# A change to a kernel

A Trainium2 kernel in raw Bass. Each change is traced through the code before it is run; then its result is given, and at the end why.

## The inputs

From the reference program:

~~~python
D_MODEL = 1024
BATCH = 1
SEQ = 256
DEPTH = 1
N_META = 16
RET_HEADS = 8
RET_QK_DIM = 128
RET_V_DIM = 128
RET_CHUNK = 128
ROPE_BASE = 10000.0
LRU_WIDTH = D_MODEL
LRU_BLOCKS = 4
LRU_BLOCK = LRU_WIDTH // LRU_BLOCKS
CONV_WIDTH = 4
LRU_C = 8.0
FFN_HIDDEN = ((8 * D_MODEL // 3 + 255) // 256) * 256
RET_QK = RET_HEADS * RET_QK_DIM
RET_V = RET_HEADS * RET_V_DIM
IN_COLS = 2 * RET_QK + 2 * RET_V + 2 * LRU_WIDTH + 2 * D_MODEL
NORM_EPS = 1e-6
CHUNK = 64
D_MIX = D_MODEL
D_MLSTM = D_MIX // 2
N_MLSTM_HEADS = 4
DH_MLSTM = D_MLSTM // N_MLSTM_HEADS
CONV_W = 4
D_GMLP = D_MIX - D_MLSTM
N_GMLP_GROUPS = 8
DG_GMLP = D_GMLP // N_GMLP_GROUPS
GMLP_BLOCK = 128
D_IN = 4 * D_MLSTM + 2 * N_MLSTM_HEADS + 2 * D_GMLP
N_EXPERT_GROUPS = 4
EXPERTS_PER_GROUP = 8
N_EXPERTS = N_EXPERT_GROUPS * EXPERTS_PER_GROUP
TOP_K = 2
D_FF_EXPERT = 512
MOE_BLOCK = 128
EPS = 1e-6
_drawn_inputs = setup_inputs
def setup_inputs(seed=0):
    out = dict(first_inputs(seed))
    for name, value in second_inputs(seed + 1).items():
        if name != "x":
            out[name + "_2"] = value
    return out
def setup_inputs(seed=0):
    import zlib
    import numpy as np
    out = dict(_drawn_inputs(seed))
    spreads = {}
    factors = {'lru_ba': 64.0,
     'lru_bx': 44.841,
     'b_igate_2': 64.0,
     'g_mlstm_out_2': 12.014,
     'g_gmlp_v_2': 49.28,
     'b_spatial_2': 64.0,
     'g_gmlp_out_2': 11.611,
     'b_router_group_2': 48.812,
     'b_router_expert_2': 24.703,
     'final_g_2': 8.382,
     'ffn_norm_w': 2.741,
     'norm2_g_2': 7.123}
    for name, (base, spread) in spreads.items():
        noise = np.random.default_rng([zlib.crc32(name.encode()), seed]).standard_normal(out[name].shape)
        drawn = base * np.exp(spread * noise) if base else spread * noise
        out[name] = __import__('jax').numpy.asarray(drawn.astype(out[name].dtype))
    for name, factor in factors.items():
        out[name] = (out[name] * factor).astype(out[name].dtype)
    return out
~~~

## The kernel

This version passes the check below. Parts that the changes do not touch are left out, as marked.

~~~python
from contextlib import ExitStack
import numpy as np
import concourse.bass as bass
from concourse import mybir
F32 = mybir.dt.float32
F32R = mybir.dt.float32r
ALU = mybir.AluOpType
ACT = mybir.ActivationFunctionType
AX = mybir.AxisListType
P = 128
D = 1024
KT = D // P
T = 256
NM = 16
# ... lines 15 to 22 left out
CAP = 64
NFIX = 4
PAIRS = (20, 16)
# ... lines 26 to 32 left out
def tables():
    f = np.float32
    inv = (f(10000.0) ** (-np.arange(0, 128, 2, dtype=f) / f(128))).astype(f)
    ang = (np.arange(TT, dtype=f)[:, None] * inv[None, :]).astype(f)
    cos, sin = np.cos(ang).astype(f), np.sin(ang).astype(f)
    rot = np.zeros((P, 2, TT), f)
    rot[:, 0] = np.concatenate([cos, cos], axis=1).T
    rot[:64, 1], rot[64:, 1] = sin.T, -sin.T
    logg = np.log(1.0 - 2.0 ** (-5.0 - np.arange(H1, dtype=np.float64)))
    d = np.arange(TT)[None, :] - np.arange(P)[:, None]
    dec = np.where(d[:, None, :] >= 0, np.exp(np.maximum(d, 0)[:, None, :] * logg[None, :, None]) * 128 ** -0.5, 0.0)
    tri = (np.arange(T)[None, :] >= np.arange(P)[:, None]).astype(f)
    neg = np.where(tri > 0, 0.0, -1.0e30).astype(f)
    sel = np.zeros((P, 4, P), f)
    for h in range(4):
        sel[h, h, :] = 1.0
    desc = np.zeros((P, 64), f)
    desc[:, 0:32] = np.arange(32, 0, -1)
    desc[:, 32:36] = np.arange(4, 0, -1)
    desc[:, 36] = -0.5
    desc[:, 37:64] = -0.5
    pl = np.zeros((P, 1024), f)
    pl[:, 0:128] = np.arange(P)[None, :] > np.arange(P)[:, None]
    pl[:, 128:256] = 1.0
    own = (np.arange(NE) < NFIX).astype(f)
    pl[:, 256:288] = own
    pl[:, 288:320] = own * CAP * np.arange(NE)
    pl[:, 320:352] = CAP * NFIX - CAP * own
    pl[:, 352:384] = 1.0
    pl[:, 384:896] = np.arange(512)
# ... lines 63 to 69 stand in the diff
    }
class Tally:
    def __init__(self, sem):
        self.sem, self.n = sem, 0
    def up(self):
        self.n += 1
        return 1
SPAN = [(0, NM), (NM, P), (NM + P, P)]
NW = 3
N_YN, N_CH, N_POS = 11, 20, 30
PROJ = [("lru0", (0, 1, 2, 3), (0, 1, 2, 3), "DDDD"), ("lru1", (0, 1, 2, 3), (4, 0, 1, 2), "DDDD"),
# ... lines 81 to 87 left out
        ("bl0", (1, 2), (0, 1), "DD"), ("bl1", (1, 2), (3, 4), "DD"),
        ("br0", (1, 2), (0, 1), "DD"), ("br1", (1, 2), (3, 4), "DD"),
        ("wo0", (1, 2), (0, 1), "DD"), ("wo1", (1, 2), (3, 4), "DD")]
PAIRED = {"wo0", "o20"}
COLUMNS = {"lru0", "lru1", "q0", "q1", "k0", "k1", "lg0", "lg1"}
for _j in range(7):
    if _j < 6:
        PROJ.append((f"g{_j}", (1, 2), (0, 1), "AA"))
    if _j == 5:
        PROJ.append((f"up{_j}", (1, 2), (2, 3), "DD"))
    if _j:
        PROJ.append((f"dn{_j - 1}", (1, 2), (), "--"))
    if _j < 5:
        PROJ.append((f"up{_j}", (1, 2), (2, 3), "DD"))
PROJ += [("qk0", (1, 2), (0, 1), "AD"), ("qk1", (1, 2), (3, 4), "AD"),
         ("ug", (1, 2), (0, 1), "AA"), ("vg", (1, 2), (3, 4), "AA"),
         ("vm", (1, 2), (0, 1), "AA"), ("so", (1, 2), (3, 4), "AA"),
         ("o20", (1, 2), (0, 1), "DD"), ("o21", (1, 2), (3, 4), "DD")]
# ... lines 106 to 127 left out
def build(nc, io, out):
    with ExitStack() as ctx:
        def sb(name, shape, dt=F32):
            return ctx.enter_context(nc.sbuf_tensor(name, shape, dt))
        def sem(name):
            return ctx.enter_context(nc.semaphore(name))
# ... lines 134 to 145 left out
        psum = [ctx.enter_context(nc.psum_tensor(f"pb{i}", [P, 512], F32)) for i in range(8)]
        with ExitStack() as cut:
            def sbr(name, shape):
                return cut.enter_context(nc.sbuf_tensor(name, shape, F32R))
# ... lines 150 to 152 left out
            st = cut.enter_context(nc.sbuf_tensor("st", [P, 4, 512], F32))
# ... lines 154 to 159 left out
        c1 = sb("c1", [P, 16])
        eid = sb("eid", [1, 40], mybir.dt.int32)
        live = sb("live", [1, 40], mybir.dt.int32)
        flag = sb("flag", [P, 1], mybir.dt.int32)
# ... lines 164 to 168 left out
        X = reg(0, 2048, 2)
# ... lines 170 to 203 left out
        XH = flat(al)[:, 0:2048].rearrange("p (a k q) -> p a k q", a=2, k=KT)
        XL = flat(bh).rearrange("p (a k q) -> p a k q", a=2, k=KT)
        XN = reg(5, 2048, 2).rearrange("p a (k q) -> p a k q", k=KT)
        X8 = X.rearrange("p a (q k) -> p a k q", k=KT)
        U, ONE, OWN, OWN64, START, ONE32, IOTA, ABOVE = (tab[:, a:b] for a, b in (
# ... lines 209 to 214 left out
        def prods(i):
            return st[:, i - 1, :]
        col, cuts, PAGE = {}, [], []
        for page, names in enumerate((ROWS0, ROWS1, ROWS2)):
            PAGE.append(sum(n for _, _, _, n in cuts))
            at = 0
            for name, n in names:
                col[name] = PAGE[page] + at
                cuts.append((name, page, at, n))
                at += n
        assert PAGE == [0, 8, P]
        n_page2 = at
# ... lines 227 to 235 left out
        s_desc, s_x, s_par, s_lru, s_c, s_dec = (sem(n) for n in ("d_desc", "d_x", "d_par", "d_lru", "d_c", "d_dec"))
        s_spa, s_c2, s_c3, s_out, s_fg = (sem(n) for n in ("d_spa", "d_c2", "d_c3", "d_out", "d_final_g"))
        s_ring = [sem(f"d_ring{i}") for i in range(NS + 5)]
        s_xc, s_first, s_mix = [sem("d_x_left"), sem("d_x_right")], [sem(f"d_first{i}") for i in range(4)], sem("d_mix")
        s_rots = sem("rot_scaled")
        s_part, s_parT, s_lpad, s_spl, s_spa_ = (sem(n) for n in ("par_turned", "par_columns", "lru_pad", "splus", "splus_act"))
        s_sq, s_nv, s_np, s_xs, s_nt, s_nh, s_nl = (sem(n) for n in (
            "squares", "mean", "rstd", "x_scaled", "x_turned", "x_hi", "x_lo"))
        s_hi, s_lo, s_mm = sem("w_hi"), sem("w_lo"), sem("w_products")
        s_ea, s_ev = sem("out_by_act"), sem("out_by_dve")
        s_conv, s_gm, s_gate = (sem(n) for n in ("conv", "gate_products", "gates"))
        s_rbc, s_rbt, s_rb = (sem(n) for n in ("scales_wide", "scales_turned", "scales_rows"))
        s_sa, s_sc, s_sqr = sem("scan_act"), sem("scan_dve"), sem("scan_sqrt")
        s_qk = sem("qkT")
        s_hs, s_hd, s_ho, s_hc = (sem(n) for n in ("head_scores", "head_decayed", "head_out", "head_copied"))
        s_zg, s_zm, s_zh, s_zl = (sem(n) for n in ("z_gelu", "z_product", "z_hi", "z_lo"))
        s_on, s_op, s_og = sem("o_mean"), sem("o_rstd"), sem("o_gated")
        s_gt, s_gh, s_gl = sem("go_turned"), sem("go_hi"), sem("go_lo")
        s_m, s_mt, s_mh, s_ml = sem("mixed"), sem("mixed_turned"), sem("mixed_hi"), sem("mixed_lo")
        s_ft, s_fh, s_fl, s_h2 = (sem(n) for n in ("hidden_turned", "hidden_hi", "hidden_lo", "residual"))
        s_f1, s_f1a, s_f1p = sem("final_dve"), sem("final_squares"), sem("final_rstd")
        s_dn, s_xh, s_xl = sem("down_half"), sem("x_normed_hi"), sem("x_normed_lo")
        s_w8h, s_w8l, s_gif, s_gia = sem("if_hi"), sem("if_lo"), sem("if_products"), sem("if_copied")
        s_qt, s_qc, s_cq, s_cs = sem("qk_turned"), sem("qk_copied"), sem("qk_conv"), sem("qk_silu")
        s_ra, s_rd, s_rc, s_rr = sem("rows_act"), sem("rows_dve"), sem("rows_turned"), sem("rows_columns")
        s_wt, s_ws = sem("ws_turned"), sem("ws_masked")
        s_ms, s_md, s_me, s_mo, s_my = (sem(n) for n in ("m_scores", "m_weights", "m_exp", "m_out", "m_scaled"))
        s_vs, s_vn, s_vp, s_sp, s_gy = (sem(n) for n in ("vg_squares", "vg_dve", "vg_rstd", "spatial", "gated"))
        s_y, s_yp, s_yt, s_yh, s_yl = (sem(n) for n in ("y_dve", "y_rstd", "y_turned", "y_hi", "y_lo"))
        s_one = sem("ones")
        s_lg, s_rt_d, s_rt_a, s_rk = sem("logits"), sem("route_dve"), sem("route_act"), sem("ranks")
        s_sel, s_gx, s_xga, s_xgd = sem("selected"), sem("gathered"), sem("gather_act"), sem("gather_dve")
        s_ch, s_sg, s_hp, s_htp, s_ht = (sem(n) for n in ("chunk_used", "silu", "hidden", "hid_turned", "hidT"))
# ... lines 269 to 274 stand in the diff
        assert N0 == len(PROJ)
        parts = []
        for i, (_, _, kn, _, n) in enumerate(chunks):
            if NAMES[i] in COLUMNS:
                parts.append([(i, b, KT, P) for b in range(4)])
                continue
            step = 1024 // n if n < 1024 else 1
            ks = list(range(0, kn, step))
            if i >= N0 - 2:
                ks = ks[2:] + ks[:2]
            parts.append([(i, k, min(step, kn - k), n) for k in ks])
# ... lines 286 to 290 left out
        for i in range(N0):
# ... lines 292 to 295 left out
            elif i == 0 or NAMES[i - 1] not in PAIRED:
# ... lines 297 to 299 left out
        for c, (p, *_) in enumerate(pieces):
# ... lines 301 to 305 left out
            elif c == PIECES[p][-1] and banks:
# ... lines 307 to 329 left out
            return slots[m % 8]
        def slot_view(s):
            if s < NS:
                return ring[:, s, :].rearrange("p (j n) -> p j n", j=2)
            if s == NS + 2:
                return R[:, 1:5:3, 0:2048]
            if s == NS + 4:
                return R[:, 3:10:6, 0:2048]
            if s == NS + 3:
# ... lines 339 to 345 stand in the diff
            v = slot_view(chunk_slot(m))
            if m % 6 < 4:
                return v[:, kk // 4, kk % 4 * 512:kk % 4 * 512 + 512]
            return v[:, kk // 2, kk % 2 * 1024:kk % 2 * 1024 + 1024]
        def chunk_here(m, NQ):
            s = chunk_slot(m)
            dense = len([i for i in range(1, N0) if i % NS == s]) if s < NS else 0
            loads = sum(2 if halves(x // 6, NQ) else 1 for x in range(m + 1) if chunk_slot(x) == s)
            return s_ring[s], 16 * dense + 16 * loads
# ... lines 355 to 380 left out
        def sync(e):
# ... lines 382 to 390 left out
            for name, page, at, n in cuts[1::2]:
                e.dma_start(prow[page][at:at + n, :], par_rows(name)).then_inc(s_par, 16)
# ... lines 393 to 399 left out
            def fixed(m, NQ):
                if not halves(m // 6, NQ):
# ... lines 402 to 406 left out
                for j in range(2):
                    v = w[2 * p + j].rearrange("(p k) n -> p k n", k=per)[:, k0:k0 + kn, :]
                    e.dma_start(chunk_view(m)[:, j], v).then_inc(s_ring[chunk_slot(m)], 16)
            e.wait_ge(s_lo, PIECES[N0 - 3][-1] + 1)
            fixed(0, PAIRS[0])
            e.wait_ge(s_y, N_YN)
            fixed(1, PAIRS[0])
            fixed(2, PAIRS[0])
            e.wait_ge(s_lo, PIECES[N0 - 2][-1] + 1)
            fixed(3, PAIRS[0])
            e.wait_ge(s_lo, PIECES[N0 - 1][-1] + 1)
            fixed(4, PAIRS[0])
# ... lines 419 to 423 left out
            def experts(NQ, ms):
                which, used = [None, None], [None, None]
                for m in ms:
                    e.wait_ge(s_ch, m - 7)
# ... lines 428 to 437 left out
                    if halves(p, NQ):
                        for j in range(2):
                            v = w[bass.ds(which[j], 1)].rearrange("a (p k) n -> p (a k) n", k=per)[:, k0:k0 + kn, :]
                            e.dma_start(chunk_view(m)[:, j], v, cond=used[j] == 1, cond_hint=True).then_inc(
# ... lines 442 to 447 left out
            def last(NQ):
                e.wait_ge(s_ch, 6 * (NQ - 2))
                e.dma_start(fg, io["final_g_2"].rearrange("(a n) -> a n", a=1).partition_broadcast(P)[:, 0, :]).then_inc(s_fg, 16)
                for i in range(2):
                    e.wait_ge(s_ln, 7 + i)
                    e.dma_start(out[0, i * P:(i + 1) * P, :], X[:, i, :]).then_inc(s_out, 16)
                e.wait_ge(s_out, 32)
            experts(PAIRS[1], range(8, 6 * COMMON))
            e.wait_ge(s_cf, 2)
# ... lines 457 to 463 left out
        def gpsimd(e):
# ... lines 465 to 509 left out
            e.dma_start(c40, io["blocks"]).then_inc(s_c3, 16)
# ... lines 511 to 515 left out
        def tensor(e):
# ... lines 517 to 541 left out
            def columns(name, q, x):
                c, b = pieces_of(name)[q], PROJ[NAMES.index(name)][2][q]
                a, at = (0, 0) if name[0] == "k" or name[:3] == "lru" else (NM, 256 * (q % 2) if name[0] == "q" else 0)
# ... lines 545 to 558 left out
            def norm_turn():
                for k in range(KT):
# ... lines 561 to 566 left out
                    at = 0
# ... lines 568 to 698 left out
            def x_turn(name, j0, banks):
                for i in (1, 2):
                    e.wait_ge(*OUT[name, i])
                turn4(banks[0], X, j0).then_inc(s_nt, 2)
                turn4(banks[1], X, j0 + 2).then_inc(s_nt, 2)
# ... lines 704 to 774 left out
            turn4(2, X, 0).then_inc(s_nt, 2)
            turn4(6, X, 2).then_inc(s_nt, 2)
            e.wait_ge(s_h2, 4)
            turn4(5, X, 4).then_inc(s_nt, 2)
            turn4(7, X, 6).then_inc(s_nt, 2)
# ... lines 780 to 918 left out
            CH = st[:, 0, :].rearrange("p (a i n) -> p a i n", a=8, i=2)[:, 6]
            e.wait_ge(s_rt_d, N_CH)
            e.wait_ge(s_c3, 32)
            e.matmul(psum[1][:, 32:96].rearrange("p (a n) -> p a n", a=2), ONE,
                     CH[:, 0:1, :].broadcast_to([P, 2, 32]), start=True, stop=False)
            e.matmul(psum[1][:, 32:64], U, CH[:, 1, :], start=False, stop=False)
            e.matmul(psum[1][:, 64:96], ONE, CH[:, 1, :], start=False, stop=True)
            e.matmul(psum[1][:, 0:32], U, CH[:, 0, :], start=True, stop=True).then_inc(s_rk, 1)
            def experts(NQ, pairs):
                SEL, SELT, WCOL, XG, YH, YL, SW, HP, HT = expert_tiles()
                NG = NQ // 2
# ... lines 930 to 935 stand in the diff
                        if kk % 2:
                            e.wait_ge(s_xga, 2 * g + kk // 2 + 1)
                        elif g == 1 and kk == 0:
                            e.wait_ge(s_xga, 2)
                        else:
                            e.wait_ge(s_ypd, 2 * (2 * (g - 1) + kk // 2))
                    for k in (2 * kk, 2 * kk + 1):
                        for i in range(2):
                            for x in (XL, XH):
                                t = e.matmul(psum[b][:, (k % 2) * 256:(k % 2 + 1) * 256], x[:, i, k, :], SEL[:, g % 2, i, :],
                                             start=i == 0 and x is XL, stop=i == 1 and x is XH)
                    t.then_inc(s_gx, 1)
                def weights_turn(g):
                    e.wait_ge(s_sw, 4 * g + 4)
                    e.wait_ge(s_hp, 2 * g + 1)
                    for c in range(2):
                        for i in range(2):
                            t = turn(psum[1][:, (2 * c + i) * P:(2 * c + i + 1) * P], SW[:, i, c * P:(c + 1) * P], P)
                    t.then_inc(s_swp, 1)
                def products(m, b):
                    p, h = m // 6, m % 6 // 2
# ... lines 957 to 962 stand in the diff
                        for j in range(2):
                            t = e.matmul(psum[b][64 * j:64 * j + 64, :], XG[g % 2][:, kk, off + 64 * j:off + 64 * j + 64],
                                         w[:, j, k, :], start=kk == 0, stop=kk == 7)
                    t.then_inc(s_ch, 1)
                def whole(p, x, b):
                    g, off = p // 2, (p % 2) * P
                    for j in range(2):
                        e.wait_ge(*chunk_here(6 * p + 2 * x + j, NQ))
                    for kk in range(KT):
                        e.wait_ge((s_xga, s_xgd)[kk // 2 % 2], 2 * g + kk // 4 + 1)
                        for j in range(2):
                            t = e.matmul(psum[b][64 * j:64 * j + 64, :], XG[g % 2][:, kk, off + 64 * j:off + 64 * j + 64],
                                         chunk_row(6 * p + 2 * x + j, kk), start=kk == 0, stop=kk == 7)
                    t.then_inc(s_ch, 2)
                def whole_down(p, more):
                    e.wait_ge(s_ht, p + 1)
                    for j in range(2):
                        e.wait_ge(*chunk_here(6 * p + 4 + j, NQ))
                    for n in range(2):
                        if n and more:
                            e.wait_ge(s_xgd, 2 * (p // 2 + 1) + p % 2 + 1)
                        elif n:
                            e.wait_ge(s_ypd, 2 * p)
                        for kk in range(4):
                            for j in range(2):
                                t = e.matmul(psum[3 - n][64 * j:64 * j + 64, :], HT[:, kk, 64 * j:64 * j + 64],
                                             chunk_row(6 * p + 4 + j, kk)[:, 512 * n:512 * n + 512], start=kk == 0,
                                             stop=kk == 3)
                    t.then_inc(s_ch, 2)
# ... lines 992 to 999 left out
                    t.then_inc(s_htp, 1)
                def combine(p, i):
                    e.wait_ge(s_swt, p // 2 + 1)
                    e.wait_ge(s_ypd, 2 * p + 2)
                    for n in range(2):
                        for y in (YL, YH):
                            t = e.matmul(psum[4 + 2 * i + n][:, :], SELT[:, p % 2, i * P:(i + 1) * P],
                                         y[:, n * 512:(n + 1) * 512], start=p == 0 and y is YL, stop=False)
                    t.then_inc(s_cb, 1)
# ... lines 1009 to 1025 stand in the diff
                            for y in (YL, YH):
                                t = e.matmul(psum[4 + 2 * i + n][:, :], SELT[:, p % 2, i * P:(i + 1) * P],
                                             y[:, n * 512:(n + 1) * 512], start=False, stop=y is YH)
                        t.then_inc(s_cb, 1)
                def down(p, more):
                    e.wait_ge(s_ht, p + 1)
                    for c in range(2):
                        m = 6 * p + 4 + c
                        w = chunk_view(m)
                        e.wait_ge(*chunk_here(m, NQ))
                        for n in range(2):
                            if c == 0 and n == 1:
                                if more:
                                    e.wait_ge(s_xgd, 2 * (p // 2 + 1) + p % 2 + 1)
                                elif p:
                                    e.wait_ge(s_ypd, 2 * p)
                            for k in range(2):
                                kk = 2 * c + k
                                for j in range(2):
                                    t = e.matmul(psum[3 - n][64 * j:64 * j + 64, :], HT[:, kk, 64 * j:64 * j + 64],
                                                 w[:, j, k, 512 * n:512 * n + 512], start=kk == 0, stop=kk == 3)
                        t.then_inc(s_ch, 1)
                for p in pairs:
# ... lines 1049 to 1052 left out
                    if not halves(p, NQ):
# ... lines 1054 to 1057 left out
                    for h in range(2) if halves(p, NQ) else ():
# ... lines 1059 to 1063 left out
                            e.wait_ge(s_swt, p // 2 + 1)
                        products(6 * p + 2 * h + 1, 1)
                    if more:
                        gather(g, 2 * (p % 2))
                    if p:
                        combine(p - 1, 0)
                    hidden_turn(p)
                    if more:
                        gather(g, 2 * (p % 2) + 1)
                    if p:
# ... lines 1074 to 1087 stand in the diff
            with e.If(over == 1):
                experts(PAIRS[0], range(COMMON, PAIRS[0]))
            with e.Else():
                experts(PAIRS[1], range(COMMON, PAIRS[1]))
        def expert_tiles():
            SW, WCOL = R[:, 6, 512:1024].rearrange("p (i n) -> p i n", i=2), sml[:, 16:18]
            XG = [R[:, a, 0:2048].rearrange("p (k n) -> p k n", k=8) for a in (2, 5)]
            YH, YL = flat(bl)[:, 0:1024], flat(bl)[:, 1024:2048]
            HT = tmpb[:, 1, :].rearrange("p (k n) -> p k n", k=4)
            return sel2[:, :, :, :], selt[:, :, :], WCOL, XG, YH, YL, SW, tmpb[:, 0, :], HT
        def scalar(e):
# ... lines 1099 to 1102 left out
            def hi():
# ... lines 1104 to 1110 left out
                elif c == PIECES[i][0]:
# ... lines 1112 to 1128 left out
            for name, page, at, n in cuts[0::2]:
                e.dma_start(prow[page][at:at + n, :], par_rows(name)).then_inc(s_par, 16)
# ... lines 1131 to 1138 left out
            for i in range(3):
# ... lines 1140 to 1145 left out
                total(xm if i == 0 else X[:, i - 1, :], sml[0:m, i:i + 1], m).then_inc(s_sq, 1)
# ... lines 1147 to 1285 left out
            for i in (1, 2):
                e.wait_ge(*OUT["wo1", i])
                e.wait_ge(s_sq, 2 + i)
                total(X[:, i - 1, :], sml[:, i:i + 1]).then_inc(s_sq, 1)
# ... lines 1290 to 1325 left out
            for i in range(2):
# ... lines 1327 to 1330 left out
                total(X[:, i, :], sml[:, 108 + i:109 + i]).then_inc(s_f1a, 1)
# ... lines 1332 to 1404 left out
            for i in (1, 2):
                e.wait_ge(*OUT["o21", i])
                e.wait_ge(*((s_sq, 6) if i == 2 else (s_vs, 2)))
                total(X[:, i - 1, :], sml[:, i:i + 1]).then_inc(s_sq, 1)
            e.wait_ge(s_np, 5)
            for i in range(2):
                e.activation(XH[:, i], X8[:, i], Copy, scale=sml[:, 1 + i:2 + i]).then_inc(s_xh, 1)
                e.activation(XN[:, i], X8[:, i], Copy, scale=sml[:, 1 + i:2 + i]).then_inc(s_xh, 1)
            M = st[:, 0, :].rearrange("p (a i n) -> p a i n", a=8, i=2)
            e.wait_ge(s_rx, 1)
            e.activation(M[:, 3, :, 0:4], M[:, 3, :, 4:8], ACT.Exp).then_inc(s_rt_a, 1)
            e.wait_ge(s_rx, 2)
            e.activation(c1[:, 14:16], c1[:, 14:16], ACT.Exp).then_inc(s_rt_a, 1)
            def experts(NQ, pairs):
                SEL, SELT, WCOL, XG, YH, YL, SW, HP, HT = expert_tiles()
                NG = NQ // 2
                def gather_out(g, kk):
                    e.wait_ge(s_gx, 4 * g + kk + 1)
                    if g >= 2:
                        e.wait_ge(s_ch, 12 * g - 14)
                    for k in (2 * kk, 2 * kk + 1):
                        t = e.activation(XG[g % 2][:, k, :], psum[2][:, (k % 2) * 256:(k % 2 + 1) * 256], Copy,
                                         scale=g2rows[:, k:k + 1])
                    t.then_inc(s_xga, 1)
                for p in pairs:
# ... lines 1430 to 1434 left out
                    e.wait_ge(s_ch, 6 * p + (3 if halves(p, NQ) else 2))
# ... lines 1436 to 1443 left out
                    for n in range(2):
                        e.wait_ge(s_ch, 6 * p + 5 + n if p == NQ - 1 else 6 * p + 6)
                        e.activation(YH[:, n * 512:(n + 1) * 512], psum[3 - n][:, :], Copy,
                                     scale=WCOL[:, p % 2:p % 2 + 1]).then_inc(s_ypa, 1)
            def last():
                for i in range(2):
# ... lines 1450 to 1452 left out
                    total(X[:, i, :], sml[:, 110 + i:111 + i]).then_inc(s_la, 1)
            experts(PAIRS[1], range(COMMON))
            e.wait_ge(s_cf, 2)
# ... lines 1456 to 1462 left out
        def vector(e):
            mult, add, sub = ALU.mult, ALU.add, ALU.subtract
            state = [0]
            def lo():
# ... lines 1467 to 1472 left out
                e.tensor_tensor(cut_view(wl, c), ring_piece(c), cut_view(wh, c), sub).then_inc(s_lo, 1)
            def two(g, dst, src, b, sem_in, sem_out):
                e.wait_ge(sem_in, g + 1)
                e.tensor_tensor(dst, psum[b][:, :].rearrange("p (a b) -> p a b", a=2), src, sub).then_inc(sem_out, 1)
            def mean(v, n):
                return e.tensor_scalar(v, v, 1.0 / n, EPS, mult, add)
            def norm_lo(k):
                e.wait_ge(s_nh, k + 1)
                e.scalar_tensor_tensor(al[:, k, :], psum[3 + k % 5][:, 0:TT], pc("mix_norm_w", k), ah[:, k, :], mult,
                                       sub).then_inc(s_nl, 1)
            def x_lo(r, j0, b, scale):
                e.wait_ge(s_nh, 8 * r + j0 + 2)
                for k in (j0, j0 + 1):
                    e.scalar_tensor_tensor(al[:, k, 0:T], psum[b][:, (k - j0) * T:(k - j0 + 1) * T], pc(scale, k), ah[:, k, 0:T],
                                           mult, sub).then_inc(s_nl, 1)
# ... lines 1488 to 1523 left out
            def scales_wide():
                e.wait_ge(s_np, 3)
                for i in range(3):
                    m = SPAN[i][1]
                    e.tensor_copy(tmpb[0:m, 0, i * P:(i + 1) * P], sml[0:m, i:i + 1].broadcast_to([m, P])).then_inc(s_rbc, 1)
# ... lines 1529 to 1680 left out
            def z_lo(k):
                e.wait_ge(s_zh, k + 1)
                e.tensor_tensor(bl[:, k, :], zf[:, k, :], bh[:, k, :], sub).then_inc(s_zl, 1)
            def o_norm(i):
# ... lines 1685 to 1689 left out
                e.tensor_tensor(o3, o3, ssq[:, i, :].unsqueeze(2).broadcast_to([P, 8, P]), mult).then_inc(s_og, 1)
# ... lines 1691 to 1765 left out
            def hidden_lo(j):
                nk = (512 if j < 5 else 256) // P
                for i in (1, 2):
                    at = (slice(None), slice(4 * (j % 2), 4 * (j % 2) + nk), slice((i - 1) * P, i * P))
                    e.wait_ge(s_fh, 2 * j + i)
                    e.tensor_tensor(bl[at], psum[1 + i][:, 0:nk * P].rearrange("p (a c) -> p a c", a=nk), bh[at],
                                    sub).then_inc(s_fl, 1)
# ... lines 1773 to 1815 left out
            e.tensor_tensor(wl8[:, :, :], wif, wh8[:, :, :], sub).then_inc(s_w8l, 1)
            s1, ss = sml[:, 108:110], sml[:, 1:3]
            def scales(q):
                if q == 0:
                    e.wait_ge(s_c2, 80)
                    for i in range(2):
                        e.wait_ge(s_h2, 3 + i)
                        e.tensor_tensor(XS[:, i, :], X[:, i, :], fnw, mult).then_inc(s_f1, 1)
                    e.wait_ge(s_f1a, 2)
                    mean(s1, D).then_inc(s_f1, 1)
                if q == 2:
                    e.wait_ge(s_f1p, 1)
                    e.wait_ge(s_f1a, 4)
                    e.tensor_tensor(ss, ss, s1, mult).then_inc(s_f1, 1)
                    e.wait_ge(s_f1, 4)
                    e.tensor_tensor(ss, ss, s1, mult).then_inc(s_f1, 1)
                    e.wait_ge(s_f1, 5)
                    mean(ss, D).then_inc(s_f1, 1)
                    for i in range(2):
                        e.tensor_scalar(X[:, i, :], XS[:, i, :], s1[:, i:i + 1], None, mult).then_inc(s_f1, 1)
                if q == 3:
                    e.wait_ge(s_f1p, 2)
                    e.tensor_tensor(ss, ss, s1, mult).then_inc(s_f1, 1)
# ... lines 1839 to 1872 left out
            e.scalar_tensor_tensor(rows(1), rows(1), 0.0, rows(2), ALU.min, sub).then_inc(s_rd, 1)
# ... lines 1874 to 1876 left out
            e.tensor_tensor(rows(5), rows(0), rows(4), sub).then_inc(s_rd, 1)
# ... lines 1878 to 1885 left out
            def ws_mask(half):
                e.wait_ge(s_wt, half + 1)
                e.tensor_tensor(WS[:, 4 * half:4 * half + 4, :], psum[6 + half][:, :].rearrange("p (g t) -> p g t", g=4),
                                tri.rearrange("p (a t) -> p a t", a=1).broadcast_to([P, 4, P]), mult).then_inc(s_ws, 1)
# ... lines 1890 to 1943 left out
            def squares(half, sums, n, at):
                v = Y[:, :, 512 * half:512 * half + 512]
                e.tensor_tensor(sq, v, v, mult).then_inc(s_y, 1)
                e.wait_ge(s_y, at + 1)
                e.tensor_reduce(sums, sq.rearrange("p a (g c) -> p (a g) c", g=512 // n), AX.X, add).then_inc(s_y, 1)
                e.wait_ge(s_y, at + 2)
                mean(sums, n).then_inc(s_y, 1)
            def normed(half, sums, n):
                g_ = 512 // n
                for i in range(2):
                    v = Y[:, i, 512 * half:512 * half + 512].rearrange("p (g c) -> p g c", g=g_)
                    e.tensor_tensor(v, v, sums[:, g_ * i:g_ * i + g_].unsqueeze(2).broadcast_to([P, g_, n]),
# ... lines 1956 to 1975 left out
            def y_lo(g, j0, b):
                e.wait_ge(s_yh, g + 1)
                for j in (j0, j0 + 1):
                    s_ = pc("g_mlstm_out_2", j) if j < 4 else pc("g_gmlp_out_2", j - 4)
                    t = e.scalar_tensor_tensor(bl[:, j, :], psum[b][:, (j - j0) * 256:(j - j0 + 1) * 256], s_, bh[:, j, :],
                                               mult, sub)
# ... lines 1982 to 2008 left out
            L = st[:, 1, 0:72].rearrange("p (i n) -> p i n", i=2)
            M = st[:, 0, :].rearrange("p (a i n) -> p a i n", a=8, i=2)
            route = Tally(s_rt_d)
            def step(op):
                op.then_inc(s_rt_d, route.up())
                e.wait_ge(s_rt_d, route.n)
            def both(c):
                return c1[:, c:c + 2]
            def wide(c, n):
                return c1[:, c:c + 2].unsqueeze(2).broadcast_to([P, 2, n])
            e.wait_ge(s_c, 144)
            e.wait_ge(s_lg, 1)
            e.wait_ge(s_np, 5)
            e.scalar_tensor_tensor(L[:, 0, :], psum[0][:, 0:36], sml[:, 1:2], rb[:, :], mult, add)
            step(e.scalar_tensor_tensor(L[:, 1, :], psum[1][:, 0:36], sml[:, 2:3], rb[:, :], mult, add))
            Lg, Le = L[:, :, 0:4], L[:, :, 4:36]
# ... lines 2025 to 2031 stand in the diff
            step(e.tensor_tensor(G, G, dg4, mult))
            step(e.tensor_reduce(both(2), G, AX.X, ALU.max))
            step(e.tensor_tensor(G, G, wide(2, 4), ALU.is_equal))
            A, OH1, OH2, CH = M[:, 2], M[:, 4], M[:, 5], M[:, 6]
            def x4(v):
                return v.rearrange("p i (g n) -> p i g n", g=4)
            step(e.tensor_scalar(B4, G, 1.0, BIG, sub, mult))
            e.tensor_tensor(x4(A)[:, 0], x4(Le)[:, 0], B4[:, 0, :].unsqueeze(2).broadcast_to([P, 4, 8]), add)
            step(e.tensor_tensor(x4(A)[:, 1], x4(Le)[:, 1], B4[:, 1, :].unsqueeze(2).broadcast_to([P, 4, 8]), add))
            def first_max(oh, c):
                step(e.tensor_reduce(both(c), A, AX.X, ALU.max))
                step(e.tensor_tensor(oh, A, wide(c, 32), ALU.is_equal))
                step(e.tensor_tensor(oh, oh, d32, mult))
                step(e.tensor_reduce(both(c + 2), oh, AX.X, ALU.max))
                step(e.tensor_tensor(oh, oh, wide(c + 2, 32), ALU.is_equal))
            first_max(OH1, 6)
            step(e.scalar_tensor_tensor(A, OH1, -BIG, A, mult, add))
            first_max(OH2, 10)
            step(e.tensor_tensor(CH, OH1, OH2, add))
# ... lines 2051 to 2057 stand in the diff
                return v.rearrange("p (a n) -> p a n", a=1).broadcast_to([P, 2, 32])
# ... lines 2059 to 2098 stand in the diff
                    e.wait_ge(s_swp, g)
                e.tensor_scalar(q, c1[:, 0:4], -256.0 * g, None, add).then_inc(s_pg, 1)
                e.wait_ge(s_pg, g + 1)
                for i in range(2):
                    w = SW[:, i, :]
                    e.tensor_scalar(w, iota, q[:, i:i + 1], c1[:, 12 + i:13 + i], ALU.is_equal, mult)
                    if i:
                        e.wait_ge(s_sw, 4 * g + 2)
                    e.tensor_scalar(S2, iota, q[:, 2 + i:3 + i], c1[:, 14 + i:15 + i], ALU.is_equal, mult).then_inc(s_sw, 1)
                    e.wait_ge(s_sw, 4 * g + 2 * i + 1)
                    e.tensor_tensor(w, w, S2, add).then_inc(s_sw, 1)
            def gather_out(g, kk):
                b = 3 if g == 0 else 2
                e.wait_ge(s_gx, 4 * g + kk + 1)
                if g >= 2:
                    e.wait_ge(s_ch, 12 * g - 14)
                for k in (2 * kk, 2 * kk + 1):
                    t = e.tensor_scalar(XG[g % 2][:, k, :], psum[b][:, (k % 2) * 256:(k % 2 + 1) * 256], g2rows[:, k:k + 1],
                                        None, mult)
                t.then_inc(s_xgd, 1)
            def block_experts():
                n = 12
                cmp = R[0:1, 6, 1024:1024 + 32 * n].rearrange("p (b e) -> p b e", b=n)
                ef = R[0:1, 6, 2088:2088 + 40 - NFIX]
                for r in range(3):
                    at = NFIX + n * r
                    if r:
                        e.wait_ge(s_eid, 2 * r)
                    e.tensor_tensor(cmp, c40[0:1, at:at + n].unsqueeze(2).broadcast_to([1, n, 32]),
                                    CI[0:1, :].rearrange("p (a n) -> p a n", a=1).broadcast_to([1, n, 32]),
                                    ALU.is_ge).then_inc(s_eid, 1)
                    e.wait_ge(s_eid, 2 * r + 1)
                    e.tensor_reduce(ef[:, n * r:n * r + n], cmp, AX.X, add).then_inc(s_eid, 1)
# ... lines 2132 to 2139 stand in the diff
            e.tensor_scalar(both(12), both(14), 1.0, None, add).then_inc(s_rw, 1)
            e.wait_ge(s_rw, 2)
            e.reciprocal(both(4), both(4)).then_inc(s_rw, 1)
            e.reciprocal(both(12), both(12)).then_inc(s_rw, 1)
            e.wait_ge(s_rw, 4)
# ... lines 2145 to 2151 stand in the diff
            gather_out(0, 3)
            def experts(NQ, pairs):
                NG = NQ // 2
                def weights_out(g):
                    e.wait_ge(s_swp, g + 1)
                    if g:
                        e.wait_ge(s_cb, 4 * g)
                    e.tensor_reduce(WCOL, psum[1][:, :].rearrange("p (c t) -> p c t", c=2), AX.X, ALU.max)
                    e.tensor_scalar(SELT, psum[1][:, :].rearrange("p (c t) -> p c t", c=2), 0.0, None,
                                    ALU.is_gt).then_inc(s_swt, 1)
                for p in pairs:
# ... lines 2163 to 2169 left out
                    e.wait_ge(s_ch, 6 * p + 4)
# ... lines 2171 to 2175 left out
                    if p:
                        e.wait_ge(s_ch, 6 * p)
                    e.tensor_copy(HT, psum[3][:, :].rearrange("p (k n) -> p k n", k=4)).then_inc(s_ht, 1)
                    if more:
                        gather_out(g, 2 * (p % 2) + 1)
# ... lines 2181 to 2184 left out
                    for n in range(2):
                        e.wait_ge(s_ypa, 2 * p + n + 1)
                        e.scalar_tensor_tensor(YL[:, n * 512:(n + 1) * 512], psum[3 - n][:, :], WCOL[:, p % 2:p % 2 + 1],
                                               YH[:, n * 512:(n + 1) * 512], mult, sub).then_inc(s_ypd, 1)
            def last(NQ):
                for n in range(2):
                    e.wait_ge(s_cb, 2 * NQ - 1 + n)
                    for i in range(2):
                        v = X[:, i, n * 512:(n + 1) * 512]
# ... lines 2194 to 2198 left out
                for i in range(2):
                    e.wait_ge(s_lp, i + 1)
                    e.scalar_tensor_tensor(X[:, i, :], X[:, i, :], sml[:, 110 + i:111 + i], fg, mult, mult).then_inc(s_ln, 1)
            experts(PAIRS[1], range(COMMON))
            over = e.value_load(flag[0:1, 0:1], min_val=0, max_val=1)
            with e.If(over == 1):
                experts(PAIRS[0], range(COMMON, PAIRS[0]))
                last(PAIRS[0])
            with e.Else():
                experts(PAIRS[1], range(COMMON, PAIRS[1]))
                last(PAIRS[1])
# ... lines 2210 to 2235 left out
~~~

## The check

Each version is built for the chip and then run in the instruction-level simulator with its race detector on. The run must end, and the outputs must be finite and agree with the reference within bounds. A version can fail by a data race, a semaphore race, a deadlock, NaN or inf, wrong values, a read of memory that it has not written, or a refusal by the build. The simulator fills memory that was never written with NaN and refuses most reads of bytes that still belong to an earlier tile.

## Change 1, to the kernel above

~~~diff
--- before.py
+++ after.py
@@ -63,7 +63,8 @@
     above = np.tile(np.arange(4, dtype=f) * CAP, (NE, 1))
     above[:NFIX, 0] = BIG
     pl[:, 896:1024] = above.reshape(1, 128)
-    blocks = np.tile(np.arange(40, dtype=f) - NFIX, (1, 1))
+    at = np.arange(40, dtype=f)
+    blocks = (at + np.where((at >= 12) & (at < 14), 18, np.where((at >= 14) & (at < 32), -2, 0)) - NFIX).astype(f)[None, :]
     return {
         "rot": rot.reshape(P, 2 * TT), "dec": dec.astype(f).reshape(P, H1 * TT),
         "neg": neg, "tri": tri[:, 0:P], "sel": sel.reshape(P, 512), "desc": desc, "place": pl, "blocks": blocks, "ident": np.eye(P, dtype=f),
@@ -269,6 +270,7 @@
         s_ypa, s_ypd, s_cb, s_sw, s_swp, s_swt = (sem(n) for n in (
             "down_act", "down_dve", "combined", "sel_weights", "sel_turned", "swT"))
         s_pg, s_rx, s_rw, s_cf = (sem(n) for n in ("weight_positions", "route_exp_in", "route_weights", "route_flag"))
+        s_pl, s_f0 = sem("slots_places"), sem("first_slots")
         s_eid, s_ln, s_lp, s_la = sem("block_experts"), sem("last_dve"), sem("last_rstd"), sem("last_squares")
         chunks = weight_chunks(io)
         N0 = len(chunks)
@@ -339,7 +341,7 @@
                 return R[:, 7:9, :].rearrange("p a b -> p (a b)")[:, 0:4096].rearrange("p (j n) -> p j n", j=2)
             return ext[:, (s - NS) * 4096:(s - NS + 1) * 4096].rearrange("p (j n) -> p j n", j=2)
         def halves(p, NQ):
-            return p in (0, NQ - 1)
+            return p in (0, NQ - 2, NQ - 1)
         def chunk_view(m):
             return slot_view(chunk_slot(m)).rearrange("p j (k n) -> p j k n", k=4 if m % 6 < 4 else 2)
         def chunk_row(m, kk):
@@ -930,6 +932,15 @@
                 def gather(g, kk):
                     b = 2 + kk % 2 if g == 0 else 2
                     e.wait_ge(s_sel, 5 * g + 5)
+                    if g == 0 and kk == 0:
+                        for k in (0, 1):
+                            o = psum[b][:, k * 256:(k + 1) * 256]
+                            for i, x in ((0, XL), (0, XH), (1, XH)):
+                                e.matmul(o, x[:, i, k, :], SEL[:, 0, i, :], start=i == 0 and x is XL, stop=False)
+                            e.wait_ge(s_xl, 2)
+                            t = e.matmul(o, XL[:, 1, k, :], SEL[:, 0, 1, :], start=False, stop=True)
+                        t.then_inc(s_gx, 1)
+                        return
                     if g == 0 and kk >= 2:
                         e.wait_ge((s_xga, s_xgd)[kk % 2], 1)
                     if g:
@@ -957,6 +968,8 @@
                     g, off = p // 2, (p % 2) * P
                     w = chunk_view(m)
                     e.wait_ge(*chunk_here(m, NQ))
+                    if m == 1:
+                        e.wait_ge(s_rt_d, N_POS)
                     for k in range(4):
                         kk = 4 * h + k
                         e.wait_ge((s_xga, s_xgd)[kk // 2 % 2], 2 * g + kk // 4 + 1)
@@ -1009,17 +1022,17 @@
                 def last_down(p):
                     e.wait_ge(s_ht, p + 1)
                     e.wait_ge(s_ypd, 2 * p)
-                    for n in range(2):
-                        for c in range(2):
-                            w = chunk_view(6 * p + 4 + c)
-                            if n == 0:
-                                e.wait_ge(*chunk_here(6 * p + 4 + c, NQ))
+                    for c in range(2):
+                        w = chunk_view(6 * p + 4 + c)
+                        e.wait_ge(*chunk_here(6 * p + 4 + c, NQ))
+                        for n in range(2):
                             for k in range(2):
                                 kk = 2 * c + k
                                 for j in range(2):
                                     t = e.matmul(psum[3 - n][64 * j:64 * j + 64, :], HT[:, kk, 64 * j:64 * j + 64],
                                                  w[:, j, k, 512 * n:512 * n + 512], start=kk == 0, stop=kk == 3)
-                        t.then_inc(s_ch, 1)
+                            if c:
+                                t.then_inc(s_ch, 1)
                     for n in range(2):
                         e.wait_ge(s_ypd, 2 * p + 1 + n)
                         for i in range(2):
@@ -1074,14 +1087,14 @@
                         combine(p - 1, 1)
                     if p % 2 == 0:
                         weights_turn(p // 2)
-                    if p == 0:
+                    if p == NQ - 1:
+                        last_down(p)
+                    elif halves(p, NQ):
                         down(p, more)
-                    elif p < NQ - 1:
+                    else:
                         whole_down(p, more)
-                    else:
-                        last_down(p)
-            e.wait_ge(s_rt_d, N_POS)
-            e.wait_ge(s_xl, 2)
+            e.wait_ge(s_xh, 4)
+            e.wait_ge(s_xl, 1)
             experts(PAIRS[1], range(COMMON))
             e.wait_ge(s_cf, 2)
             over = e.value_load(flag[0:1, 0:1], min_val=0, max_val=1)
@@ -2025,7 +2038,6 @@
             G, B4, E4, D4 = M[:, 0, :, 0:4], M[:, 0, :, 4:8], M[:, 3, :, 0:4], M[:, 3, :, 4:8]
             dg4 = desc[:, 32:36].rearrange("p (a n) -> p a n", a=1).broadcast_to([P, 2, 4])
             d32 = desc[:, 0:32].rearrange("p (a n) -> p a n", a=1).broadcast_to([P, 2, 32])
-            e.memset(st[:, 1, 256:257], 0.0)
             step(e.tensor_reduce(both(0), Lg, AX.X, ALU.max))
             step(e.tensor_tensor(G, Lg, wide(0, 4), ALU.is_equal))
             e.tensor_tensor(D4, Lg, wide(0, 4), sub).then_inc(s_rx, 1)
@@ -2051,7 +2063,7 @@
             assert route.n == N_CH
             e.tensor_tensor(both(14), both(10), both(6), sub).then_inc(s_rx, 1)
             CE, CI, BH, DD = M[:, 0, 0, :], M[:, 0, 1, :], M[:, 1, 0, :], M[:, 1, 1, :]
-            CMP, EX = st[:, 1, 128:256].rearrange("p (e c) -> p e c", e=32), st[:, 1, 256:288]
+            CMP, EX = U.rearrange("p (e c) -> p e c", e=32), ONE[:, 0:32]
             RK, SUM, PV = psum[1][:, 0:64].rearrange("p (i n) -> p i n", i=2), M[:, 7], M[:, 2]
             tot = psum[1][:, 64:96]
             def row(v):
@@ -2059,40 +2071,22 @@
             def left_over(i):
                 e.wait_ge(s_xh, 2 * i + 2)
                 e.tensor_tensor(XL[:, i], XN[:, i], XH[:, i], sub).then_inc(s_xl, 1)
-            left_over(0)
-            e.wait_ge(s_rk, 1)
-            step(e.tensor_tensor(CMP, tot.unsqueeze(2).broadcast_to([P, 32, 4]), ABOVE.rearrange("p (e c) -> p e c", e=32),
-                                 ALU.is_gt))
-            step(e.tensor_reduce(CE, CMP, AX.X, add))
-            step(e.tensor_tensor_scan(EX[:, 1:32], ONE32[:, 0:31], CE[:, 0:31], 0.0, mult, add))
-            e.tensor_tensor_scan(CI, ONE32, CE, 0.0, mult, add).then_inc(s_cf, 1)
-            step(e.scalar_tensor_tensor(BH, EX, float(CAP), START, mult, add))
-            e.wait_ge(s_cf, 1)
-            e.tensor_scalar(flag[:, :], CI[:, 31:32], float(2 * PAIRS[1] - NFIX), None, ALU.is_gt).then_inc(s_cf, 1)
-            step(e.tensor_tensor(DD, OWN, BH, mult))
-            e.tensor_tensor(SUM, RK, row(BH), add)
-            step(e.tensor_tensor(DD, OWN64, DD, sub))
-            step(e.scalar_tensor_tensor(PV, RK, float(CAP), row(DD), ALU.is_lt, mult))
-            step(e.tensor_tensor(PV, PV, SUM, add))
-            OH = M[:, 4:6]
-            step(e.tensor_tensor(OH, OH, PV.unsqueeze(1).broadcast_to([P, 2, 2, 32]), mult))
-            step(e.tensor_reduce(c1[:, 0:4].rearrange("p (a i) -> p a i", a=2), OH, AX.X, add))
-            assert route.n == N_POS
             SEL, SELT, WCOL, XG, YH, YL, SW, HP, HT = expert_tiles()
             S2 = R[:, 6, 0:256]
             pg = [sml[:, 4:8], sml[:, 24:28]]
             iota = IOTA[:, 0:256]
             def select(g):
-                q = pg[0]
-                e.tensor_scalar(q, c1[:, 0:4], -256.0 * g, None, add).then_inc(s_sel, 1)
+                q, slot = pg[0], iota if g else IOTA[:, 1:257]
+                if g:
+                    e.tensor_scalar(q, c1[:, 0:4], -256.0 * g, None, add).then_inc(s_sel, 1)
                 e.wait_ge(s_sel, 5 * g + 1)
                 if g >= 2:
                     e.wait_ge(s_gx, 4 * (g - 1))
                 for i in range(2):
                     s1 = SEL[:, g % 2, i, :]
-                    e.tensor_scalar(s1, iota, q[:, i:i + 1], None, ALU.is_equal).then_inc(s_sel, 1)
+                    e.tensor_scalar(s1, slot, q[:, i:i + 1], None, ALU.is_equal).then_inc(s_sel, 1)
                     e.wait_ge(s_sel, 5 * g + 2 * i + 2)
-                    e.scalar_tensor_tensor(s1, iota, q[:, 2 + i:3 + i], s1, ALU.is_equal, add).then_inc(s_sel, 1)
+                    e.scalar_tensor_tensor(s1, slot, q[:, 2 + i:3 + i], s1, ALU.is_equal, add).then_inc(s_sel, 1)
             def select_weights(g):
                 q = pg[1]
                 if g:
@@ -2132,8 +2126,40 @@
                 e.wait_ge(s_eid, 6)
                 e.tensor_scalar(eid[:, NFIX:40], ef, float(NE - 1), None, ALU.min).then_inc(s_eid, 1)
                 e.tensor_scalar(live[:, NFIX:40], ef, float(NE - 1), None, ALU.is_le).then_inc(s_eid, 1)
+            def first_slots():
+                OH0 = M[:, 7, 0, 0:16].rearrange("p (a i e) -> p a i e", a=2, i=2)
+                N4, V4 = (M[:, 7, 1, 8 * a:8 * a + 8].rearrange("p (i e) -> p i e", i=2) for a in range(2))
+                e.scalar_tensor_tensor(N4, RK[:, :, 0:NFIX], 1.0, row(OWN64)[:, :, 0:NFIX], add, add).then_inc(s_f0, 1)
+                e.wait_ge(s_f0, 1)
+                e.scalar_tensor_tensor(V4, RK[:, :, 0:NFIX], float(CAP), N4, ALU.is_lt, mult).then_inc(s_f0, 1)
+                e.wait_ge(s_f0, 2)
+                e.tensor_tensor(OH0, M[:, 4:6, :, 0:NFIX], V4.unsqueeze(1).broadcast_to([P, 2, 2, NFIX]), mult).then_inc(s_f0, 1)
+                e.wait_ge(s_f0, 3)
+                e.tensor_reduce(pg[0].rearrange("p (a i) -> p a i", a=2), OH0, AX.X, add).then_inc(s_sel, 1)
+            left_over(0)
+            e.wait_ge(s_rk, 1)
+            e.memset(EX[:, 0:1], 0.0)
+            first_slots()
             select(0)
             left_over(1)
+            step(e.tensor_tensor(CMP, tot.unsqueeze(2).broadcast_to([P, 32, 4]), ABOVE.rearrange("p (e c) -> p e c", e=32),
+                                 ALU.is_gt))
+            step(e.tensor_reduce(CE, CMP, AX.X, add))
+            step(e.tensor_tensor_scan(EX[:, 1:32], ONE32[:, 0:31], CE[:, 0:31], 0.0, mult, add))
+            e.tensor_tensor_scan(CI, ONE32, CE, 0.0, mult, add).then_inc(s_cf, 1)
+            step(e.scalar_tensor_tensor(BH, EX, float(CAP), START, mult, add))
+            gather_out(0, 1)
+            e.wait_ge(s_cf, 1)
+            e.tensor_scalar(flag[:, :], CI[:, 31:32], float(2 * PAIRS[1] - NFIX), None, ALU.is_gt).then_inc(s_cf, 1)
+            step(e.tensor_tensor(DD, OWN, BH, mult))
+            e.tensor_tensor(SUM, RK, row(BH), add)
+            step(e.tensor_tensor(DD, OWN64, DD, sub))
+            step(e.scalar_tensor_tensor(PV, RK, float(CAP), row(DD), ALU.is_lt, mult))
+            step(e.tensor_tensor(PV, PV, SUM, add))
+            OH = M[:, 4:6]
+            step(e.tensor_tensor(OH, OH, PV.unsqueeze(1).broadcast_to([P, 2, 2, 32]), mult))
+            step(e.tensor_reduce(c1[:, 0:4].rearrange("p (a i) -> p a i", a=2), OH, AX.X, add))
+            assert route.n == N_POS
             e.wait_ge(s_rt_a, 1)
             e.tensor_reduce(both(4), E4, AX.X, add).then_inc(s_rw, 1)
             e.wait_ge(s_rt_a, 2)
@@ -2145,7 +2171,17 @@
             e.tensor_tensor(both(12), both(12), both(4), mult).then_inc(s_rw, 1)
             e.wait_ge(s_rw, 5)
             e.tensor_tensor(both(14), both(12), both(14), mult).then_inc(s_rw, 1)
-            gather_out(0, 1)
+            c4, t4 = c1[:, 0:4], [M[:, 7, 0, 4 * a:4 * a + 4] for a in range(3)]
+            e.tensor_scalar(t4[0], c4, 12.0 * CAP, 2.0 * CAP, ALU.is_ge, mult)
+            e.tensor_scalar(t4[1], c4, 30.0 * CAP, -20.0 * CAP, ALU.is_ge, mult).then_inc(s_pl, 1)
+            e.tensor_scalar(t4[2], c4, 32.0 * CAP, 18.0 * CAP, ALU.is_ge, mult).then_inc(s_pl, 1)
+            e.wait_ge(s_pl, 1)
+            e.tensor_tensor(t4[0], t4[0], t4[1], add).then_inc(s_pl, 1)
+            e.wait_ge(s_pl, 2)
+            e.tensor_tensor(t4[2], t4[2], c4, add).then_inc(s_pl, 1)
+            e.wait_ge(s_pl, 4)
+            e.tensor_tensor(c4, t4[0], t4[2], add).then_inc(s_pl, 1)
+            e.wait_ge(s_pl, 5)
             select(1)
             e.wait_ge(s_rw, 6)
             select_weights(0)
~~~

### Trace

1. The hunks in order.
 - `tables`: `blocks` becomes a permuted slot-to-block list, float32 [1, 40].
 - Two new semaphores, `s_pl` and `s_f0`.
 - `halves` gains pair `NQ - 2`.
 - `gather(0, 0)` gets its own matmul order in `psum[2]`, with `s_xl` 2 in the middle.
 - `products` waits for `s_rt_d` 30 at m = 1.
 - `last_down` puts c outside n.
 - The dispatch sends pair 14 to `down`; the entry waits become `s_xh` 4 and `s_xl` 1.
 - The memset of `st[:, 1, 256]` goes; CMP and EX move into `U` and `ONE`.
 - `select(0)` reads `pg[0]` as slot + 1, against `IOTA[:, 1:257]`.
 - `first_slots` is new; the routing steps move after `select(0)`; `gather_out(0, 1)` moves up.
 - `c4` is remapped through `t4`, in `M[:, 7]`.

2. Does the permutation agree on both sides? Slots 12, 13 hold blocks 30, 31, and slots 14..31 hold 12..29. The inverse adds 2 blocks from 12, then -20 from 30, then 18 from 32. Block 11 gives 11, 12 gives 14, 29 gives 31, 30 gives 12, 31 gives 13, 32 gives 32. The two are inverse, and slots 0..3 stay fixed. `.astype(f)[None, :]` keeps [1, 40].

3. If blocks 30 and 31 are unused, pair 6 may skip its loads. Would its ring slots be unwritten? `chunk_slot` uses `slots[m % 8]` on its printed last line, and the first two pairs, which hold the four fixed experts, span m = 0..11, so every residue has been loaded by then. Old finite weights meet zero gathered columns.

4. `halves` with NQ = 16 is true for 0, 14, 15. Count pair 14: `products` gives `s_ch` 85, 86, 87, 88, and `down` gives 89, 90. Scalar waits 6·14 + 3 = 87 for the gate, whose second half is m = 86 and makes 87. Vector waits 88, and the down output waits 90. `chunk_here` uses the same `halves`, so two loads count 32. The loader's `s_ch >= m - 7` still means chunk m - 8 was consumed. In `down`, `psum[2]` waits `s_ypd` 28 if no further gather is due. COMMON and the helper lines of the loader are left out; a mismatch between NQ = 16 and NQ = 20 could matter only in the overflow branch.

5. `last_down`, p = 15. Trip c = 0 fills kk 0, 1 of `psum[3]` then `psum[2]`; c = 1 does kk 2, 3 and increments after n = 0 and n = 1, giving 95 and 96. Scalar waits `6 * p + 5 + n`, that is 95 for `psum[3]` and 96 for `psum[2]`. Open groups are in different banks or, for the two j, in different quadrants of one bank, so no `start` clears another's bits. Both banks are freed by `s_ht` 16 and `s_ypd` 30, waited at the top.

6. May `U` and `ONE` be overwritten? TensorE reads them in the rank matmuls; the last carries `then_inc(s_rk, 1)`. The Trainium skill states that matmuls start and complete in program order (TensorE: Matmul & The Clock Gate), so `s_rk` 1 covers all four. The memset of `EX[:, 0:1]` and the CMP write both follow `e.wait_ge(s_rk, 1)`. No later printed line reads `U` or `ONE`. The load of the table is ordered by TensorE's `s_c3` 32 before `s_rk`.

7. The memset has no increment. Does BH see column 0? Many Vector instructions lie between, and the steps on CMP, CE and EX each increment `s_rt_d` and are waited before BH. The Trainium skill describes the Vector queue as strict FIFO, and the memset precedes those waited instructions, so `EX[:, 0]` is written.

8. `first_slots`: N4 = RK + 1 + OWN64, V4 = (RK < 64)·N4, OH0 = onehots·V4, reduced to four columns in `pg[0]`. Each read is preceded by `s_f0` 1, 2, 3. Views: 16 elements at `M[:, 7, 0]`, two of 8 at `M[:, 7, 1]`; none overlap. Each instruction has one PSUM input. OH0 has three free dims; the tensor-tensor layout carries three-dimensional patterns, so it fits. `M[:, 4:6]` still holds raw onehots, since the multiplication by PV now comes later.

9. Is this the old position for 0..255? The old value was RK + 64e for an own expert with RK < 64. Everything else lands at 256 or above: START is 256 for others, and 192 plus RK ≥ 64 for overflow. So the group 0 columns are identical; slot + 1 matches IOTA from 1, and zero matches nothing.

10. `s_sel` for g = 0: reduce 1, wait 1; i = 0 makes 2, wait 2, then 3; i = 1 makes 4, wait 4, then 5. TensorE waits 5. For g = 1, the offset op makes 6 and the wait is 6.

11. Gather (0, 0): XL[0], XH[0], XH[1], wait `s_xl` 2, XL[1]. The group for k = 0 ends before k = 1 starts in the other half of the bank, so its cleared bits lose nothing. `s_xh` 4 at the entry covers XH and earlier Scalar reads of banks. `left_over(1)` follows `select(0)` without waiting on TensorE.

12. The removed N_POS wait: what did it protect? RK and `tot` in `psum[1]`. The first printed later write there is `products(1, 1)`, which now waits 30. Steps after 20: CMP, CE, EX, BH, DD, DD, PV, PV, OH, reduce, ten in all, so the assert holds and RK is finished.

13. Does moving `gather_out(0, 1)` deadlock? Vector waits `s_gx` 2, with `s_rt_d` at 24. TensorE needs `s_sel` 5 and `s_xl` 2 for gathers 0 and 1, both already issued. Product m = 0 itself needs `s_xgd` 1 for kk 2, so gather 1 must precede it and also m = 1. Vector then goes on to 30. XG[0] is written only after TensorE passed `s_xh` 4.

14. `t4` reuses SUM's columns; SUM was last read by a waited PV step. `s_pl`: t4[1] gives 1, t4[2] 2, the sum 3, t4[2] + c4 gives 4, c4 gives 5. Wait 1 covers t4[0], issued earlier on the same FIFO queue; wait 2 covers t4[2]; wait 4 covers both addends; wait 5 precedes `select(1)`. All increments come from one engine, so no wait has two possible sources.

15. No certain fault was found. The riskiest new accesses are the overwrites of `U` and `ONE` and the early start of TensorE; `e.wait_ge(s_rk, 1)` closes the first, and `e.wait_ge(s_rt_d, N_POS)` at m = 1 closes the second. The remaining doubt sits in left-out lines, COMMON and the loader. The forecast is a pass.

Verdict before the run: it passes the check (chance of passing: 80 in 100).

### Result

The version passed the check. It also gave the right result on a Trainium2 chip.

## Why change 1 passed

A near version failed with a data race:

~~~text
PsumBankConflict: PSUM bank conflict (core 0): DVE READ(pb1) and the earlier PE WRITE(pb1) both use PSUM bank 1, partitions 0-31, and nothing orders them: the earlier instruction is PE instruction #3137 and engine DVE is only synchronized with PE instructions through #3126.
Prior Instruction I-9078 :  PE Matmult wait:S[gather_act]>=1 out=[dt.float32@pb1_set:[[512, 64], [1, 512]]] in=[dt.float32@R_set+15912:[[22000, 128], [1, 512]], dt.float32@R_set+4656:[[22000, 128], [1, 64]]] start_tensor_calc=False stop_tensor_calc=False tile_size=(128, 64) tile_position=(0, 0) 
[cut]
~~~

From that version to this one:

~~~diff
--- before.py
+++ after.py
@@ -969,4 +969,6 @@
                     w = chunk_view(m)
                     e.wait_ge(*chunk_here(m, NQ))
+                    if m == 1:
+                        e.wait_ge(s_rt_d, N_POS)
                     for k in range(4):
                         kk = 4 * h + k
~~~

The place most exposed is PSUM bank 1. The diff removes `e.wait_ge(s_rt_d, N_POS)` from TensorE's entry, so TensorE starts gathering while Vector still reads ranks through `RK`, a view of `psum[1]`. Two such reads come after `gather_out(0, 1)`: `SUM` and the first `PV` step. Of Vector's gather outputs, product m = 0 needs only `s_xgd` 1, which that call gives (its other waits, `s_xga` 1 and its weights, do not depend on the two reads), so TensorE can reach `products(1, 1)` and write all 512 columns of `psum[1]` early. Now `if m == 1: e.wait_ge(s_rt_d, N_POS)` holds it until 30, after both reads; earlier passing code had the same wait before `experts`.

The near version differs by that wait alone. Its message names a `DVE READ(pb1)` against a TensorE matmul that waits `S[gather_act]>=1`, writes 64 partitions by 512 and reads at `R_set+4656`. That is 256 past 4400, the start of `XG[0]` if R's rows are 22000/10 long (R's shape is left out), so likely kk = 1 of m = 1. The message does not name the Vector instruction; likely it is `SUM` or that `PV` step.

The deciding rule is in the message and in the Trainium skill on PSUM: two engines on one bank and quadrant need a semaphore between them. Here the bytes overlap too, so ranks could also be lost.

The trace in hindsight. Steps 12 and 13 decided it: ten steps from 20 to 30 recount correctly, `products(1, 1)` is the first later printed write of bank 1, and m = 0 needs `s_xgd` 1, given after count 24. One sentence of step 8 is false, without consequence: only the N4 and V4 instructions of `first_slots` have a PSUM input, and the OH0 product and the reduce have none. Step 3 rests on a left-out `slots` list and assumed loads; step 4 leaves the loader's helpers and COMMON open; step 11's remark on earlier Scalar reads of banks is a guess. The pass settles these only for the loads and the branch that the inputs take; which those are, and the other branch, no run shown tells.

To carry over. When a wait at an engine's entry is removed so it can start sooner, list the PSUM banks that wait guarded and find, before the engine's first later write of each bank, a wait that covers the other engine's last read.
